# A change to a kernel

A Trainium2 kernel in raw Bass. Each change is traced through the code before it is run; then its result is given, and at the end why.

## The inputs

From the reference program:

~~~python
D_MODEL = 2048
BATCH = 1
SEQ = 128
DEPTH = 1
DEC_BATCH = 1
DEC_SEQ = 512
PAST_LEN = 128
GRID_W = 64
N_HEADS = 12
HEAD_DIM = 128
D_ATTN = N_HEADS * HEAD_DIM
D_SSM = 512
SSM_GROUP = 16
N_GROUPS = D_SSM // SSM_GROUP
STATE_DIM = 64
D_MIX = D_ATTN + D_SSM
D_IN = 3 * D_ATTN + D_SSM
WIN_H = 8
WIN_W = 16
Q_COL_BLOCK = 16
K_COL_BLOCK = 32
N_COL_BLOCKS = GRID_W // Q_COL_BLOCK
CTX_Q_BLOCK = 128
N_EXPERTS = 16
EXPERT_FF = 1024
CAPACITY_FACTOR = 2
EPS = 1e-6
NEG_INF = -1e30
kernel_name = "hymba_natten_s5_ec_diffusion_step"
~~~

The reference program's inputs, by name, type and shape:

~~~text
x_prompt: float32 [1, 128, 2048]
x_sample: float32 [1, 512, 2048]
cache_k: float32 [1, 1, 128, 12, 128]
cache_v: float32 [1, 1, 128, 12, 128]
state_ssm_re: float32 [1, 1, 2, 32, 64]
state_ssm_im: float32 [1, 1, 2, 32, 64]
c: float32 [1, 2048]
c_ctx: float32 [2048]
w_ada: float32 [1, 2048, 12288]
b_ada: float32 [1, 12288]
norm1_g: float32 [1, 2048]
norm2_g: float32 [1, 2048]
w_in: float32 [1, 2048, 5120]
q_norm_g: float32 [1, 128]
k_norm_g: float32 [1, 128]
rel_pos_bias: float32 [1, 12, 15, 31]
ssm_a_re: float32 [1, 2, 32, 64]
ssm_a_im: float32 [1, 2, 32, 64]
ssm_log_dt: float32 [1, 2, 32]
ssm_b_re: float32 [1, 2, 32, 64, 16]
ssm_b_im: float32 [1, 2, 32, 64, 16]
ssm_c_re: float32 [1, 2, 32, 16, 64]
ssm_c_im: float32 [1, 2, 32, 16, 64]
ssm_d: float32 [1, 512]
w_glu: float32 [1, 512, 512]
b_glu: float32 [1, 512]
w_out: float32 [1, 2048, 2048]
w_router: float32 [1, 2048, 16]
w_expert_gate: float32 [1, 16, 2048, 1024]
w_expert_up: float32 [1, 16, 2048, 1024]
w_expert_down: float32 [1, 16, 1024, 2048]
~~~

## The kernel

This version passes the check below. Parts that the changes do not touch are left out, as marked.

~~~python
from contextlib import ExitStack, contextmanager
import math
import numpy as np
import concourse.bass as bass
from concourse import mybir
F32 = mybir.dt.float32
U32 = mybir.dt.uint32
ALU = mybir.AluOpType
ACT = mybir.ActivationFunctionType
AX = mybir.AxisListType.X
P = 128
D = 2048
KT = D // P
N_CTX = 128
N_LAT = 512
TOK = N_CTX + N_LAT
TT = TOK // P
GRID_W = 64
ROWS = N_LAT // GRID_W
HEADS = 12
HD = 128
D_ATTN = HEADS * HD
D_SSM = 512
STATE = 64
SSM_C = 16
MIX_T = (D_ATTN + D_SSM) // P
CHUNKS_M = D_SSM // P
QS = 4
EXPERTS = 16
FF = 1024
CAP_L = 2 * N_LAT // EXPERTS
CAP_C = 2 * N_CTX // EXPERTS
SLOTS = CAP_L + CAP_C
EPS = 1e-6
NEG = -1e30
RPB_W = 31
RPB_H = 15
SPAN = 7 * RPB_W + 32 + 16
RPB_PAD = 16
SEG = 32
NSEG = N_LAT // SEG
BANK = 512
ADA_MIX = 2 * D // BANK
assert ADA_MIX // 2 == TT - 1, "a tile of x after every two pieces"
ADA_LATE = 4 * D // (8 * CHUNKS_M)
KEY_START = [0, 64, 192, 256]
VARIANT = [0, 1, 1, 2]
BIAS_OFF = [16, 8, 0]
START = 12
RING_SLOTS = 8
class Chain:
    def __init__(self, eng, sem):
        self.eng, self.sem, self.base, self.k = eng, sem, 0, 0
    def mark(self, ins):
        ins.then_inc(self.sem, 1)
        self.k += 1
    def wait(self):
        self.eng.wait_ge(self.sem, self.base + self.k)
    def link(self, ins):
        self.mark(ins)
        self.wait()
    @contextmanager
    def body(self, i, per):
        start, self.base, self.k = self.base + self.k, self.base + self.k + i * per, 0
        yield
        assert self.k == per, (self.k, per)
        self.base, self.k = start, 0
    def passed(self, n):
        self.base = self.base + n
def trunk_step(nc, t, out):
    ctx = ExitStack()
    with ctx:
        def sb(name, shape, dt=F32):
            return ctx.enter_context(nc.sbuf_tensor(name, shape, dt))
        free = []
        def sem(name):
            return ctx.enter_context(nc.semaphore(name))
        def free_sem(name, start=START):
            s = sem(name)
            free.append((s, start))
            return s
        def apart(eng):
            eng.sem_inc(s_steps, 1)
        mod_d = nc.dram_tensor("mod_rows", (2, 6 * D), F32, kind="Internal").ap()
        h2_d = nc.dram_tensor("h2_rows", (TOK, D), F32, kind="Internal").ap()
        PS = ctx.enter_context(nc.psum_tensor("PS", [P, 8 * BANK], F32))
        def bank(b, n=BANK, at=0):
            return PS[:, b * BANK + at:b * BANK + at + n]
        consts = sb("consts", [P, 352])
# ... lines 90 to 111 left out
        def at(start):
            used[0] = start
        def take(n, parts=P):
            a = used[0]
            used[0] += n
            assert used[0] <= 31880, used[0]
            return work[0:parts, a:a + n]
# ... lines 119 to 121 left out
        BT = take(2048).rearrange("p (m d c l) -> p m (d c l)", m=4, d=2, c=2)
        CT = take(3072).rearrange("p (m d c l) -> p m d c l", m=4, d=2, c=3)
# ... lines 124 to 208 left out
        RING = RING_SLOTS
        w_ring = [work[:, i * 4096:(i + 1) * 4096] for i in range(RING - 1)] + [hT_[:, 6144:6144 + 4096]]
        gate2 = mixT_[0:SLOTS, 0:D]
        xs = [mixT_[0:SLOTS, D * (1 + i):D * (2 + i)] for i in range(2)]
        y_e = [mixT_[0:SLOTS, D * (3 + i):D * (4 + i)] for i in range(2)]
        xsT = [hT_[:, i * 1280:(i + 1) * 1280].rearrange("p (k s) -> p k s", k=KT) for i in range(2)]
        act_g = hT_[:, 2560:2560 + 8 * SLOTS]
        actT = [hT_[:, 3200 + i * 640:3840 + i * 640].rearrange("p (k s) -> p k s", k=8) for i in range(2)]
        s_eps = sem("s_eps")
        s_xsum = sem("s_xsum")
# ... lines 219 to 323 left out
        s_gate2 = sem("s_gate2")
        s_w = [sem(f"s_w{i}") for i in range(RING)]
        s_row = sem("s_row")
        s_row_to = sem("s_row_to")
        s_gath = [sem(f"s_gath{i}") for i in range(2)]
        s_xsT = sem("s_xsT")
        s_xsev = sem("s_xsev")
        s_used = free_sem("s_used")
        s_sg = sem("s_sg")
        s_hh = free_sem("s_hh")
        s_ye = free_sem("s_ye")
        s_scat = sem("s_scat")
        s_added = free_sem("s_added")
        s_cload = sem("s_cload")
        s_xss = sem("s_xss")
        s_finm = free_sem("s_finm")
        s_fin = sem("s_fin")
        s_dve = sem("s_dve")
        s_pool = sem("s_pool")
        s_biased = sem("s_biased")
        s_rsum = sem("s_rsum")
        s_rstd = sem("s_rstd")
        s_h2m = sem("s_h2m")
        y_out, new_k, new_v, st_re, st_im = (out[n] for n in ("y", "new_k", "new_v", "st_re", "st_im"))
        w_in_v = t["w_in"].rearrange("(k p) n -> p k n", p=P)
        w_ada_v = t["w_ada"].rearrange("(k p) n -> p k n", p=P)
        w_out_v = t["w_out"].rearrange("(k p) n -> p k n", p=P)
        w_gate_v = t["w_gate"].rearrange("e (p k) n -> p e k n", p=P)
        w_up_v = t["w_up"].rearrange("e (p k) n -> p e k n", p=P)
        w_down_v = t["w_down"].rearrange("e (k p) n -> p e k n", p=P)
        def done_gate_up(e):
            return 8 if isinstance(e, int) and e == 0 else 12 * e + 4
        def windows(a):
            if a == 4:
                return [(64, TT - 1, 0, P)]
            first = KEY_START[a]
            if first % P == 0:
                local = [(64, first // P, 0, P), (64 + P, first // P + 1, 0, P)]
            else:
                return [(0, first // P, 64, P), (P, first // P + 1, 0, P), (64 + 256, None, 0, P),
                        (2 * P, first // P + 2, 0, 64)]
            return local + [(64 + 256, None, 0, P)]
        def more_heads(g):
            return not isinstance(g, int) or g < HEADS - 1
        def heads_in_turn(eng, step):
            step(0, 0, 0, None)
            with eng.Fori(0, HEADS // 2 - 1) as i:
                step(2 * i + 1, 1, i, 2 * i)
                step(2 * i + 2, 0, i + 1, 2 * i + 1)
            step(HEADS - 1, 1, HEADS // 2 - 1, HEADS - 2)
            step(None, 0, None, HEADS - 1)
        block = ctx.enter_context(nc.Block())
        @block.sync
        def _(sp):
            for s, n in free:
                sp.sem_inc(s, n)
            sp.dma_start(consts[:, :], t["consts"]).then_inc(s_const, 16)
            with sp.Fori(0, ADA_MIX // 2) as i:
                for s in range(2):
                    n = 2 * i + s
                    sp.wait_ge(s_ada_mm, START + n - 1)
                    apart(sp)
                    sp.wait_ge(s_mod, START + n - 1)
                    apart(sp)
                    sp.dma_start(w_ada_ring[s], w_ada_v[:, :, bass.ds(n * BANK, BANK)]).then_inc(s_ada[s], 16)
                    sp.dma_start(b_ada_ring[s], t["b_ada"][:, bass.ds(n * BANK, BANK)].to_broadcast([2, BANK]))\
                        .then_inc(s_ada[s], 16)
            for s in range(2):
# ... lines 392 to 397 left out
            sp.wait_ge(s_tab, 1)
            with sp.Fori(0, CHUNKS_M) as m:
                sp.wait_ge(s_u, START + m)
                apart(sp)
# ... lines 402 to 410 left out
            def head_weights(h, s):
                for j in range(3):
                    sp.dma_start(w_qkv[s][:, :, j, :], w_in_v[:, :, bass.ds(h * P + j * D_ATTN, P)])\
                        .then_inc(s_wqkv[s], 16)
            def head_cache(h, s):
                sp.dma_start(kc_in[s], t["cache_k"][:, bass.ds(h * P, P)]).then_inc(s_cache[s], 16)
                sp.dma_start(vc[s], t["cache_v"][:, bass.ds(h * P, P)]).then_inc(s_cache[s], 16)
# ... lines 418 to 427 left out
            head_cache(1, 1)
            with sp.Fori(1, HEADS // 2) as i:
                for s in range(2):
                    h = 2 * i + s
# ... lines 432 to 444 left out
            for n in range(4):
                s = n % 2
                if n >= 2:
                    sp.wait_ge(s_omm, START + 5 * (n - 1))
                sp.dma_start(w_out_ring[s], w_out_v[:, :, n * BANK:(n + 1) * BANK]).then_inc(s_wout[s], 16)
                if n == 0:
                    sp.dma_start(x1, t["x"].rearrange("(t p) d -> p t d", p=P)).then_inc(s_xre, 16)
                if n >= 2:
                    sp.wait_ge(s_x1, START + 5 * (n - 1))
                for c in range(2):
                    sp.dma_start(gate1[s][:, c, :], mod_d[1 - c:2 - c, 2 * D + n * BANK:2 * D + (n + 1) * BANK]
                                 .to_broadcast([P, BANK])).then_inc(s_g1[s], 16)
            sp.wait_ge(s_pv, START + 5 * HEADS)
            sp.wait_ge(s_o, START + 5 * HEADS)
            for s in range(2):
                sp.wait_ge(s_kvout[s], 32 + 32 * (HEADS // 2))
            for dst, part in ((scale2, 4), (shift2, 3)):
                for c in range(2):
                    sp.dma_start(dst[:, c, :], mod_d[1 - c:2 - c, part * D:(part + 1) * D].to_broadcast([P, D]))\
                        .then_inc(s_n2load, 16)
            sp.dma_start(norm2, t["norm2"].to_broadcast([P, D])).then_inc(s_n2load, 16)
            sp.dma_start(w_r, t["w_router"].rearrange("(k p) e -> p k e", p=P)).then_inc(s_n2load, 16)
            def piece(e, j, r):
                dst = w_ring[r % RING]
                if j < 8:
                    src = (w_gate_v, w_up_v)[j % 2][:, bass.ds(e, 1), 4 * (j // 2):4 * (j // 2) + 4, :]
                    dst = dst.rearrange("p (k n) -> p k n", k=4)
                else:
                    src = w_down_v[:, bass.ds(e, 1), 2 * (j - 8):2 * (j - 8) + 2, :]
                    dst = dst.rearrange("p (k n) -> p k n", k=2)
                sp.dma_start(dst, src.rearrange("p e k n -> p (e k) n")).then_inc(s_w[r % RING], 16)
            sp.wait_ge(s_omm, START + 5 * 4)
            for j in range(4):
                piece(0, j, j)
            sp.wait_ge(s_x1, START + 5 * 4)
            sp.wait_ge(s_h2, TT)
            piece(0, 4, 4)
            piece(0, 5, 5)
            sp.wait_ge(s_slot, 1)
            piece(0, 6, 6)
            sp.wait_ge(s_x1out, 16 * TT)
            piece(0, 7, 7)
            def next_piece(e, j, r, before):
                sp.wait_ge(s_used, START + before + r - RING + 1)
                apart(sp)
                piece(e, j, r)
            with sp.Fori(0, EXPERTS // 2 - 1) as i:
                for s in range(2):
                    for j in range(8):
                        next_piece(2 * i + 1 + s, j, 8 + 12 * s + j, 24 * i)
                    for j in range(8, 12):
                        next_piece(2 * i + s, j, 8 + 12 * s + j, 24 * i)
            last = 24 * (EXPERTS // 2 - 1)
            for j in range(8):
                next_piece(EXPERTS - 1, j, 8 + j, last)
            for j in range(8, 12):
                next_piece(EXPERTS - 2, j, 8 + j, last)
            for j in range(8, 12):
                next_piece(EXPERTS - 1, j, 12 + j, last)
            sp.wait_ge(s_scat, 16 * EXPERTS)
        @block.scalar
        def _(act):
            act.dma_start(x_in, t["x"][0:P, :]).then_inc(s_x, 16)
            act.dma_start(crow, t["c_rows"]).then_inc(s_small, 16)
            for name, r, n in (("b_glu", 0, 4), ("ssm_d", 4, 4), ("norm1", 8, 16), ("q_norm", 24, 1), ("k_norm", 25, 1)):
                act.dma_start(prow[r:r + n, :], t[name]).then_inc(s_small, 16)
            act.dma_start(ldt, t["log_dt"]).then_inc(s_rows, 16)
            for dst, name in ((r_are, "a_re"), (r_aim, "a_im"), (r_h0r, "h0_re"), (r_h0i, "h0_im")):
                act.dma_start(dst, t[name]).then_inc(s_rows, 16)
            act.wait_ge(s_bzero, 2)
            for c, name in enumerate(("b_re", "b_im")):
                v = bexp[:, c, :].rearrange("p (t g e) -> p t g e", t=32, g=2)
                for g in range(2):
                    src = t[name].rearrange("(r g) p c -> g p r c", g=2)[g]
                    act.dma_start(v[64 * g:64 * g + 64, :, g, :], src).then_inc(s_bload, 16)
            for c, name in enumerate(("c_re", "c_im")):
                v = cexp[:, c, :].rearrange("p (t l) -> p t l", t=8)
                for q in range(QS):
                    for g in range(2):
                        src = t[name].rearrange("(m q g) c p -> q g c m p", q=QS, g=2)[q, g]
                        row = 32 * q + 16 * g
                        act.dma_start(v[row:row + 16, :, 64 * g:64 * g + 64], src).then_inc(s_cload, 16)
            act.wait_ge(s_pt, 1)
            act.wait_ge(s_pcol, 1)
            act.activation(cT[:, :], bank(0, 32, 32), ACT.Silu).then_inc(s_ct, 1)
            act.wait_ge(s_rows, 80)
            act.activation(r_tmp[0][:, 0:2], ldt, ACT.Exp).then_inc(s_ract, 1)
# ... lines 532 to 536 left out
            def x_sums(i):
                act.wait_ge(s_x, 16 * (i + 1))
                act.wait_ge(s_xt, START + 4 * i)
                act.activation(x_n, x_in, ACT.Square, accum_out=small[:, 0:1]).then_inc(s_xsum, 1)
                act.wait_ge(s_xsum, i + 1)
                act.wait_ge(s_eps, 1)
                act.activation(small[:, 1:2], small[:, 0:1], ACT.Sqrt, bias=eps[:, :], scale=1 / D).then_inc(s_xss, 1)
            def x_turned(i):
                for b in range(4):
                    act.wait_ge(s_xt, START + 4 * i + b + 1)
                    act.activation(hT[:, 4 * b:4 * b + 4, bass.ds(i * P, P)], bank(4 + b).rearrange("p (k t) -> p k t", k=4),
                                   ACT.Copy).then_inc(s_xev, 1)
            x_sums(0)
            x_turned(0)
            with act.Fori(0, ADA_MIX // 2) as i:
                act.wait_ge(s_xn, START + i + 1)
                act.dma_start(x_in, t["x"][bass.ds(i * P + P, P), :]).then_inc(s_x, 16)
                x_sums(i + 1)
                for s in range(2):
                    act.wait_ge(s_mod, START + 2 * i + s + 1)
                    act.dma_start(mod_d[:, bass.ds((2 * i + s) * BANK, BANK)], mod_ring[s]).then_inc(s_modout[s], 16)
                x_turned(i + 1)
            for n in range(4):
# ... lines 560 to 576 left out
            def context_phases(m, j):
                act.wait_ge(s_table, 8 * m + j + 1)
                act.activation(rot[j % 3][:, :, N_LAT:TOK], rot[j % 3][:, :, 0:N_CTX], ACT.Copy).then_inc(s_rot, 1)
            act.wait_ge(s_tab, 1)
            with act.Fori(0, CHUNKS_M) as m:
                act.wait_ge(s_y, START + 8 * m)
                act.wait_ge(s_back, START + 8 * m)
# ... lines 584 to 588 left out
                for dst, src in ((E2m, E2), (E1m, E1)):
                    src = src.rearrange("p c (d m q) s -> p (c d) m (q s)", d=2, m=4)[:, :, bass.ds(m, 1), :]
                    one.append((dst.rearrange("p c d q s -> p (c d) (q s)"), src.rearrange("p a m n -> p a (m n)")))
                for n, which in enumerate((0, 5, 6)):
                    src = lanev[:, which, :].rearrange("p (d m q) -> p d m q", d=2, m=4)[:, :, bass.ds(m, 1), :]
                    one.append((lanem[:, n], src.rearrange("p d m q -> p d (m q)")))
# ... lines 595 to 627 left out
            def slot(g, gs, k):
                if g is None:
                    return
                if k < 5:
                    n, b = 5 * g + k, (gs + k) % 2
                    act.wait_ge(s_mx, START + n + 1)
                    act.wait_ge(s_pT, START + n - 1)
                    w = 3 * P if k < 4 else P
                    act.activation(probs[b][:, 64:64 + w], bank(6, w), ACT.Exp, bias=small[:, 2 + b:3 + b],
                                   accum_out=small[:, 4 + b:5 + b]).then_inc(s_ex, 1)
                if 1 <= k < 6:
# ... lines 639 to 642 left out
                    if w == 4 * P:
                        act.activation(probsT_half[64:P, 0:P], bank(7, P)[64:P, :], ACT.Copy)
                        act.activation(probsT_half[0:64, P:2 * P], bank(7, P, 3 * P)[0:64, :], ACT.Copy)
                        act.activation(probsT[:, 0:2 * P], bank(7, 2 * P, P), ACT.Copy).then_inc(s_pTev, 1)
                    else:
                        act.activation(probsT[:, 0:w], bank(7, w), ACT.Copy).then_inc(s_pTev, 1)
            def root(h, which):
                act.wait_ge(s_ss, START + 2 * h + which + 1)
                act.activation(rstd, bank(4, TOK), ACT.Sqrt, bias=eps[:, :], scale=1 / HD).then_inc(s_root, 1)
            def step(h, s, pair, g):
                gs = 1 - s
                if h is None:
                    for k in range(7):
                        slot(g, gs, k)
                    return
                slot(g, gs, 0)
                slot(g, gs, 1)
# ... lines 660 to 688 left out
            heads_in_turn(act, step)
            with act.Fori(0, 2) as i:
                for s in range(2):
                    n = 2 * i + s
                    for tt in range(TT):
                        act.wait_ge(s_x1, START + 5 * n + tt + 1)
                        act.wait_ge(s_ss2, START + 5 * n + tt)
                        act.activation(junk, x1[:, tt, bass.ds(n * BANK, BANK)], ACT.Square,
                                       accum_out=ssq[:, tt, bass.ds(n, 1)]).then_inc(s_ss2, 1)
            for tt in range(TT):
# ... lines 699 to 704 left out
                for b in range(4):
                    act.wait_ge(s_h2T, 4 * tt + b + 1)
                    if tt >= 2:
                        act.wait_ge(s_logit, tt - 1)
                    act.activation(h2T[tt % 2][:, 4 * b:4 * b + 4, :], bank(b).rearrange("p (k t) -> p k t", k=4), ACT.Copy)\
                        .then_inc(s_h2Tev, 1)
                act.wait_ge(s_nmx, tt + 1)
                act.activation(aff[:, tt, :], bank(4 + tt % 2, 16), ACT.Exp, bias=stat[:, tt, 2:3],
                               accum_out=stat[:, tt, 3:4]).then_inc(s_eaff, 1)
            act.wait_ge(s_h2out[0], 48)
            act.wait_ge(s_h2out[1], 32)
            act.wait_ge(s_logit, TT)
            act.dma_start(gate2[0:CAP_L, :], mod_d[1:2, 5 * D:6 * D].to_broadcast([CAP_L, D])).then_inc(s_gate2, 16)
            act.dma_start(gate2[CAP_L:SLOTS, :], mod_d[0:1, 5 * D:6 * D].to_broadcast([CAP_C, D])).then_inc(s_gate2, 16)
            def tokens_out(e, s):
                for b in range(4):
                    act.wait_ge(s_xsT, 4 * e + b + 1)
                    act.activation(xsT[s][:, 4 * b:4 * b + 4, :].rearrange("p k s -> p (k s)"),
                                   bank(7, 4 * SLOTS), ACT.Copy).then_inc(s_xsev, 1)
            def hidden(e):
                act.wait_ge(s_used, START + done_gate_up(e))
                act.wait_ge(s_hh, START + 2 * e)
                act.activation(act_g[:, 0:6 * SLOTS], bank(0, 6 * SLOTS), ACT.Silu).then_inc(s_sg, 1)
                act.activation(act_g[:, 6 * SLOTS:8 * SLOTS], bank(1, 2 * SLOTS), ACT.Silu).then_inc(s_sg, 1)
            act.wait_ge(s_x1out, 16 * TT)
            tokens_out(0, 0)
            hidden(0)
            tokens_out(1, 1)
            with act.Fori(0, EXPERTS // 2 - 1) as i:
                for s in range(2):
                    hidden(2 * i + 1 + s)
                    tokens_out(2 * i + 2 + s, s)
            hidden(EXPERTS - 1)
        @block.tensor
        def _(pe):
            def turn(dst, src, parts=P):
                return pe.transpose(dst, src, ident[0:parts, 0:parts])
            pe.wait_ge(s_const, 16)
            pe.wait_ge(s_small, 96)
            turn(bank(0, 26), prow, 26)
            turn(bank(0, 32, 32), crow, 32).then_inc(s_pt, 1)
            pe.wait_ge(s_rows, 80)
            pe.wait_ge(s_rdve, 3)
            for n, src in enumerate((r_tmp[2], r_tmp[7], r_tmp[6], r_tmp[10], r_tmp[11], r_h0r, r_h0i)):
                last = turn(bank(1, 32, 32 * n), src, 32)
            last.then_inc(s_lane, 1)
            def turn_x(i):
                pe.wait_ge(s_xn, START + i + 1)
                pe.wait_ge(s_xev, START + 4 * i)
                for b in range(4):
                    for k in range(4):
                        last = turn(bank(4 + b, P, k * P), x_n[:, (4 * b + k) * P:(4 * b + k + 1) * P])
                    last.then_inc(s_xt, 1)
            turn_x(0)
            pe.wait_ge(s_ct, 1)
            with pe.Fori(0, ADA_MIX // 2) as i:
                for s in range(2):
                    pe.wait_ge(s_ada[s], 32 * (i + 1))
                    pe.wait_ge(s_mod, START + 2 * i + s - 1)
                    for k in range(KT):
                        last = pe.matmul(bank(2 + s)[0:2, :], cTv[:, :, k], w_ada_ring[s][:, k, :],
                                         start=(k == 0), stop=(k == KT - 1))
# ... lines 767 to 786 left out
            def bu(m, j):
                q, d = j // 2, j % 2
                pe.wait_ge(s_rmul, START + 8 * m + j)
                rows = slice(32 * q, 32 * q + 32)
                for c in range(2):
                    for col, n in ((0, N_LAT), (N_LAT, N_CTX)):
                        last = pe.matmul(bank(2 * c, n, col), BTm[rows, d, c, :], uT[rows, d, col:col + n],
                                         start=True, stop=True)
                last.then_inc(s_bu, 1)
            def y(m, j):
                q, d = j // 2, j % 2
                pe.wait_ge(s_back, START + 8 * m + j + 1)
                pe.wait_ge(s_backp, START + 8 * m + j + 1)
                if j == 0:
                    pe.wait_ge(s_yu, START + m)
                for col, n in ((0, N_LAT), (N_LAT, N_CTX)):
                    for x, kind in enumerate((0, 1, 2, 2)):
                        last = pe.matmul(bank(4, n, col)[32 * q:32 * q + 32, :], CTm[:, d, kind, 32 * q:32 * q + 32],
                                         back[:, x, col:col + n], start=(d == 0 and x == 0), stop=(d == 1 and x == 3))
                last.then_inc(s_y, 1)
            def late_rows(m, j):
                pe.wait_ge(s_late[j % 2], 32 * (4 * m + j // 2 + 1))
                pe.wait_ge(s_late_row, START + 8 * m + j - 1)
                dst = bank(6 + j % 2, ADA_LATE)[0:2, :]
                for k in range(KT):
                    pe.matmul(dst, cTv[:, :, k], w_late[j % 2][:, k, :], start=(k == 0), stop=False)
                pe.matmul(dst, ones[0:1, 0:2], b_late[j % 2], start=False, stop=True).then_inc(s_late_mm, 1)
            with pe.Fori(0, CHUNKS_M) as m:
                pe.wait_ge(s_wu, 16 * (m + 1))
                pe.wait_ge(s_uev, START + 2 * m)
# ... lines 817 to 848 left out
            def slot(g, gs, k):
                if g is None:
                    return
                if k < 5:
                    n = 5 * g + k
# ... lines 854 to 859 left out
                    if k < 4:
                        pe.matmul(bank(6, 256), q, kT[gs][:, KEY_START[k]:KEY_START[k] + 256], start=True, stop=True)
                        pe.matmul(bank(6, P, 256), q, kcT[gs], start=True, stop=True).then_inc(s_sc, 1)
                    else:
                        pe.matmul(bank(6, P), q, kT[gs][:, N_LAT:TOK], start=True, stop=True).then_inc(s_sc, 1)
                if 1 <= k < 6:
                    n = 5 * g + k - 1
                    pe.wait_ge(s_pn, n + 1)
                    pe.wait_ge(s_pTev, START + n)
                    for x, (col, _, _, _) in enumerate(windows(k - 1)):
                        last = turn(bank(7, P, x * P), probs[(gs + k - 1) % 2][:, col:col + P])
                    last.then_inc(s_pT, 1)
                if 2 <= k:
                    a, n = k - 2, 5 * g + k - 2
                    pe.wait_ge(s_pTev, START + n + 1)
                    pe.wait_ge(s_o, START + n)
                    if a == 0 and more_heads(g):
                        pe.wait_ge(s_root, START + 2 * g + 3)
                    if a == 3 and more_heads(g):
                        pe.wait_ge(s_root, START + 2 * g + 4)
                    if a == 4 and more_heads(g):
                        pe.wait_ge(s_knev, START + g + 2)
                    dst = bank(5, P)
                    ws = windows(a)
                    for x, (_, tile, lo, hi) in enumerate(ws):
                        v = vc[gs] if tile is None else vS[gs][:, tile, :]
                        if len(ws) < 4:
                            p = probsT[:, x * P:(x + 1) * P]
                        else:
                            p = {0: probsT_half[:, 0:P], 1: probsT[:, 0:P], 2: probsT[:, P:2 * P],
                                 3: probsT_half[:, P:2 * P]}[x]
# ... lines 891 to 893 left out
            def values(h, s, tile):
                if tile == 0:
                    pe.wait_ge(s_qn, h + 1)
                for k in range(KT):
                    last = pe.matmul(bank(2 * s, P, tile * P), hT[:, k, tile * P:(tile + 1) * P], w_qkv[s][:, k, 2, :],
                                     start=(k == 0), stop=(k == KT - 1))
                if tile >= 3:
                    last.then_inc(s_vmm, 1)
            def step(h, s, pair, g):
                gs = 1 - s
                if h is None:
                    for k in range(7):
                        slot(g, gs, k)
                    return
                pe.wait_ge(s_wqkv[s], 48 * (pair + 1))
                pe.wait_ge(s_kn, START + h)
                def part(which, dst, col, n, ks):
                    for k in ks:
                        last = pe.matmul(bank(dst, n, col), w_qkv[s][:, k, which, :], hT[:, k, col:col + n],
                                         start=(k == 0), stop=(k == KT - 1))
                    return last
                part(0, 2 * s, 0, N_LAT, range(0, KT // 2))
                slot(g, gs, 0)
# ... lines 917 to 928 left out
                for col, n in ((0, N_LAT), (N_LAT, N_CTX)):
                    last = pe.matmul(bank(4, n, col), ones, sq[0][:, col:col + n], start=True, stop=True)
                last.then_inc(s_ss, 1)
                slot(g, gs, 2)
# ... lines 933 to 940 left out
                for col, n in ((0, N_LAT), (N_LAT, N_CTX)):
                    last = pe.matmul(bank(4, n, col), ones, sq[1][:, col:col + n], start=True, stop=True)
                last.then_inc(s_ss, 1)
                values(h, s, 2)
# ... lines 945 to 954 left out
            pe.wait_ge(s_o, START + 5 * HEADS)
            with pe.Fori(0, 2) as i:
                for s in range(2):
                    pe.wait_ge(s_wout[s], 16 * (i + 1))
# ... lines 959 to 969 left out
                    if tt:
                        pe.wait_ge(s_h2Tev, 4 * (tt - 1) + b + 1)
                    for k in range(4):
                        last = turn(bank(b, P, k * P), h2[tt % 2][:, (4 * b + k) * P:(4 * b + k + 1) * P])
                    last.then_inc(s_h2T, 1)
                if tt >= 2:
                    pe.wait_ge(s_aff, tt - 1)
                for b in range(4):
                    pe.wait_ge(s_h2Tev, 4 * tt + b + 1)
                    for k in range(4 * b, 4 * b + 4):
                        last = pe.matmul(bank(4 + tt % 2, 16), h2T[tt % 2][:, k, :], w_r[:, k, :], start=(k == 0),
                                         stop=(k == KT - 1))
                last.then_inc(s_logit, 1)
            for tt in range(TT):
                pe.wait_ge(s_aff, tt + 1)
                dst = bank(6, P, P * tt) if tt < 4 else bank(7, P)
                last = turn(dst[0:EXPERTS, :], aff[:, tt, :])
            last.then_inc(s_affT, 1)
            pe.wait_ge(s_top, 1)
            turn(bank(0, 16)[0:SLOTS, :], top_v, 16)
            turn(bank(0, 16, 16)[0:SLOTS, :], top_f, 16).then_inc(s_topT, 1)
            def turn_four(e, s, b):
                pe.wait_ge(s_xsev, 4 * e + b)
                for k in range(4 * b, 4 * b + 4):
                    last = turn(bank(7, SLOTS, (k - 4 * b) * SLOTS), xs[s][:, k::KT], SLOTS)
                last.then_inc(s_xsT, 1)
            def hidden_at(u, f):
                return bank(2 * u, SLOTS, f * SLOTS) if f < 6 else bank(1, SLOTS, (2 * u + f - 6) * SLOTS)
            def landed(r, rounds):
                pe.wait_ge(s_w[r % RING], 16 * (rounds + r // RING + 1))
            def gate_up(e, s, r0, rounds):
                pe.wait_ge(s_xsev, 4 * e + 4)
                pe.wait_ge(s_hh, START + 2 * e)
                for j in range(8):
                    landed(r0 + j, rounds)
                    u = j % 2
                    w = w_ring[(r0 + j) % RING].rearrange("p (k n) -> p k n", k=4)
                    for k in range(4 * (j // 2), 4 * (j // 2) + 4):
                        for f in range(8):
                            opens = k == 0 and (f == 0 or (f == 6 and u == 0))
                            for h in range(2):
                                last = pe.matmul(hidden_at(u, f)[64 * h:64 * h + 64, :],
                                                 w[:, k % 4, f * P + 64 * h:f * P + 64 * h + 64], xsT[s][:, k, :],
                                                 start=opens, stop=(k == KT - 1), skip_group_check=True)
                    last.then_inc(s_used, 1)
            def down(e, s, r0, rounds, tokens):
                pe.wait_ge(s_hh, START + 2 * e + 2)
                pe.wait_ge(s_ye, START + 4 * e)
                for j in range(4):
                    landed(r0 + j, rounds)
                    w = w_ring[(r0 + j) % RING].rearrange("p (k n) -> p k n", k=2)
                    for k in range(2):
                        for c in range(4):
                            last = pe.matmul(bank(3 + c)[0:SLOTS, :], actT[s][:, 2 * j + k, :],
                                             w[:, k, c * BANK:(c + 1) * BANK],
                                             start=(j == 0 and k == 0), stop=(j == 3 and k == 1))
                    last.then_inc(s_used, 1)
                    if tokens is not None:
                        if j == 0:
                            pe.wait_ge(s_gath[tokens[1]], tokens[2])
                        turn_four(tokens[0], tokens[1], j)
            for e in range(2):
                pe.wait_ge(s_gath[e], 16)
                for b in range(4):
                    turn_four(e, e, b)
                if e == 0:
                    gate_up(0, 0, 0, 0)
            with pe.Fori(0, EXPERTS // 2 - 1) as i:
                for s in range(2):
                    gate_up(2 * i + 1 + s, 1 - s, 8 + 12 * s, 3 * i)
                    down(2 * i + s, s, 16 + 12 * s, 3 * i, (2 * i + 2 + s, s, 16 * (i + 2)))
            last_round = 3 * (EXPERTS // 2 - 1)
            gate_up(EXPERTS - 1, 1, 8, last_round)
            down(EXPERTS - 2, 0, 16, last_round, None)
            down(EXPERTS - 1, 1, 20, last_round, None)
        @block.vector
        def _(dve):
            ch = Chain(dve, s_dve)
            TT_, TS_, STT = dve.tensor_tensor, dve.tensor_scalar, dve.scalar_tensor_tensor
            dve.wait_ge(s_pt, 1)
            dve.tensor_copy(pcol[:, :], bank(0, 26)).then_inc(s_pcol, 1)
            dve.wait_ge(s_pcol, 1)
            ch.link(TS_(q_gain[:, :], q_gain_raw, HD ** -0.5, None, ALU.mult))
            dve.memset(eps[:, :], EPS).then_inc(s_eps, 1)
            dve.wait_ge(s_rows, 80)
            dve.wait_ge(s_ract, 1)
            r = r_tmp
            for half in range(2):
                cols = slice(64 * half, 64 * half + 64)
                dt = r[0][:, half:half + 1]
                ch.mark(TS_(r[3][:, cols], r_aim[:, cols], dt, None, ALU.mult))
                last = TS_(r[1][:, cols], r_are[:, cols], dt, None, ALU.mult)
                if half == 0:
                    ch.mark(last)
            last.then_inc(s_rdve, 1)
            ch.wait()
            MAGIC = 1.5 * 2.0 ** 23
            C1 = 6.28125
            C2 = float(np.float32(np.floor((2 * math.pi - C1) * 2 ** 21) / 2 ** 21))
            C3 = 2 * math.pi - C1 - C2
            ch.link(TS_(r[5], r[3], 1 / (2 * math.pi), MAGIC, ALU.mult, ALU.add))
            ch.link(TS_(r[5], r[5], MAGIC, None, ALU.subtract))
            ch.link(STT(r[4], r[5], -C1, r[3], ALU.mult, ALU.add))
            ch.link(STT(r[4], r[5], -C2, r[4], ALU.mult, ALU.add))
            ch.link(STT(r[4], r[5], -C3, r[4], ALU.mult, ALU.add))
# ... lines 1075 to 1082 left out
            ch.link(TT_(r[13], r_aim, r_aim, ALU.mult))
            ch.mark(TS_(r[8], r[8], 1.0, None, ALU.subtract))
            ch.link(TT_(r[12], r[12], r[13], ALU.add))
            ch.mark(dve.reciprocal(r[12], r[12]))
# ... lines 1087 to 1096 left out
            def x_norm(i):
                dve.wait_ge(s_xss, i + 1)
                ch.link(dve.reciprocal(small[:, 9:10], small[:, 1:2]))
                TS_(x_n, x_in, small[:, 9:10], None, ALU.mult).then_inc(s_xn, 1)
            x_norm(0)
            with dve.Fori(0, ADA_MIX // 2) as i, ch.body(i, 1):
                x_norm(i + 1)
                for s in range(2):
# ... lines 1105 to 1121 left out
            def rotate_in(m, j):
                dve.wait_ge(s_rot, 8 * m + j + 1)
                dve.wait_ge(s_bu, 8 * m + j + 1)
                R = rot[j % 3]
                for x, (src, ph) in enumerate(((0, 0), (2, 1), (2, 0), (0, 1))):
                    last = TT_(prod[j % 2][:, x], bank(src, TOK), R[:, ph], ALU.mult)
                last.then_inc(s_rmul, 1)
# ... lines 1129 to 1142 left out
            def rotate_back(m, j):
# ... lines 1144 to 1147 left out
                dve.wait_ge(s_y, START + n)
                for x, (c, ph) in enumerate(((0, 0), (1, 1))):
                    for sl in ((slice(0, TOK),) if d == 0 else (slice(0, N_LAT), slice(N_LAT, TOK))):
                        dst = back[:, x, sl] if d == 0 else back[:, x, sl][:, ::-1]
                        last = TT_(dst, gsc[:, c, sl], rot[j % 3][:, ph, sl], ALU.mult)
                last.then_inc(s_back, 1)
                dve.wait_ge(s_back, START + n + 1)
                dve.wait_ge(s_backp, START + n + 1)
                at_ = TOK - 1 if d == 0 else N_LAT
                ch.mark(TT_(finm[:, 0, d, q:q + 1], back[:, 0, at_:at_ + 1], back[:, 1, at_:at_ + 1], ALU.subtract))
                TT_(finm[:, 1, d, q:q + 1], back[:, 2, at_:at_ + 1], back[:, 3, at_:at_ + 1], ALU.add).then_inc(s_finm, 1)
            with dve.Fori(0, CHUNKS_M) as m, ch.body(m, 18):
                dve.wait_ge(s_smcopy, 7 * (m + 1))
                dve.wait_ge(s_uev, START + 2 * (m + 1))
# ... lines 1162 to 1191 left out
            def slot(g, gs, k):
                if g is None:
                    return
                if k < 5:
# ... lines 1196 to 1198 left out
                    if k < 4:
                        dve.wait_ge(s_biasm, START + g + 1)
                        TT_(bank(6, 256), bank(6, 256), biasm[gs][:, VARIANT[k], :], ALU.add).then_inc(s_biased, 1)
                        dve.wait_ge(s_biased, 4 * g + k + 1)
                    dve.tensor_reduce(small[:, 2 + b:3 + b], bank(6, w), AX, ALU.max, negate=True).then_inc(s_mx, 1)
                if k >= 2:
                    a, n = k - 2, 5 * g + k - 2
# ... lines 1206 to 1214 left out
            def normed(h, s, which, dst, src, gain, done):
                dve.wait_ge(s_root, START + 2 * h + which + 1)
                dve.reciprocal(rstd, rstd).then_inc(s_rstd, 1)
                dve.wait_ge(s_rstd, 2 * h + which + 1)
                STT(dst, bank(src, TOK), gain, rstd, ALU.mult, ALU.mult).then_inc(done, 1)
# ... lines 1220 to 1250 left out
            def norm(tt):
                c = 0 if tt < 4 else 1
                dve.wait_ge(s_nroot, tt + 1)
                ch.link(dve.reciprocal(stat[:, tt, 1:2], stat[:, tt, 5:6]))
                if tt >= 2:
                    dve.wait_ge(s_h2out[tt % 2], 16 * (tt // 2))
                    dve.wait_ge(s_h2T, 4 * (tt - 1))
                STT(h2[tt % 2], x1[:, tt, :], stat[:, tt, 1:2], scale2[:, c, :], ALU.mult, ALU.mult).then_inc(s_h2m, 1)
            def route(tt):
                dve.wait_ge(s_logit, tt + 1)
                dve.tensor_reduce(stat[:, tt, 2:3], bank(4 + tt % 2, 16), AX, ALU.max, negate=True).then_inc(s_nmx, 1)
                dve.wait_ge(s_eaff, tt + 1)
                ch.link(dve.reciprocal(stat[:, tt, 4:5], stat[:, tt, 3:4]))
                TS_(aff[:, tt, :], aff[:, tt, :], stat[:, tt, 4:5], None, ALU.mult).then_inc(s_aff, 1)
            for tt in range(TT + 1):
                if tt < TT:
# ... lines 1267 to 1287 left out
            ch.mark(dve.tensor_copy(slot_gate, bank(0, 16)[0:SLOTS, :]))
            dve.tensor_copy(slot_row, bank(0, 16, 16)[0:SLOTS, :]).then_inc(s_slot, 1)
            ch.wait()
            dve.wait_ge(s_gate2, 32)
            def hidden(e, s):
                dve.wait_ge(s_used, START + done_gate_up(e))
                dst = actT[s].rearrange("p k s -> p (k s)")
                dve.wait_ge(s_sg, 2 * e + 1)
                TT_(dst[:, 0:6 * SLOTS], bank(2, 6 * SLOTS), act_g[:, 0:6 * SLOTS], ALU.mult).then_inc(s_hh, 1)
                dve.wait_ge(s_sg, 2 * e + 2)
                TT_(dst[:, 6 * SLOTS:8 * SLOTS], bank(1, 2 * SLOTS, 2 * SLOTS), act_g[:, 6 * SLOTS:8 * SLOTS], ALU.mult)\
                    .then_inc(s_hh, 1)
            def result(e, s):
                dve.wait_ge(s_added, START + e)
                dve.wait_ge(s_used, START + 12 * e + (20 if not isinstance(e, int) or e < EXPERTS - 1 else 12))
                for j in range(4):
                    cols = slice(j * BANK, (j + 1) * BANK)
                    STT(y_e[s][:, cols], bank(3 + j)[0:SLOTS, :], slot_gate[:, bass.ds(e, 1)], gate2[:, cols],
                        ALU.mult, ALU.mult).then_inc(s_ye, 1)
            hidden(0, 0)
            with dve.Fori(0, EXPERTS // 2 - 1) as i:
# ... lines 1309 to 1315 left out
        def _(pool):
            ch = Chain(pool, s_pool)
            TT_ = pool.tensor_tensor
            pool.memset(mixT_[:, 4096:4096 + 2048], 0.0).then_inc(s_bzero, 1)
            pool.memset(cexp.rearrange("p c n -> p (c n)"), 0.0).then_inc(s_bzero, 1)
            def complex_product(re, im, a, b, scratch):
                t0, t1 = scratch
                ch.mark(TT_(t0, a[0], b[0], ALU.mult))
                ch.link(TT_(t1, a[1], b[1], ALU.mult))
                ch.link(TT_(re, t0, t1, ALU.subtract))
                ch.mark(TT_(t0, a[0], b[1], ALU.mult))
                ch.link(TT_(t1, a[1], b[0], ALU.mult))
                ch.link(TT_(im, t0, t1, ALU.add))
            pool.wait_ge(s_bload, 64)
            pool.wait_ge(s_pcol, 2)
            def spread(x):
                return x.rearrange("p (t n) -> p t n", t=32)
# ... lines 1333 to 1357 left out
            def table(m, j):
# ... lines 1359 to 1364 left out
                R = rot[j % 3]
                e1 = [E1m[:, c, d, q, :].unsqueeze(2).to_broadcast([P, NSEG, SEG]) for c in range(2)]
                e2 = [E2m[:, c, d, q, :].unsqueeze(1).to_broadcast([P, NSEG, SEG]) for c in range(2)]
                def grid(x):
                    return x[:, 0:N_LAT].rearrange("p (a s) -> p a s", a=NSEG)
# ... lines 1370 to 1379 left out
            def add_parts(m, j):
                n = 8 * m + j
                pool.wait_ge(s_rmul, START + n + 1)
                apart(pool)
                pool.wait_ge(s_scan, START + n)
                apart(pool)
                pr = prod[j % 2]
                ch.mark(TT_(rin[:, 0], pr[:, 0], pr[:, 1], ALU.add))
                TT_(rin[:, 1], pr[:, 2], pr[:, 3], ALU.subtract).then_inc(s_radd, 1)
# ... lines 1389 to 1436 left out
            for tt in range(TT):
                pool.wait_ge(s_h2m, tt + 1)
                apart(pool)
                TT_(h2[tt % 2], h2[tt % 2], shift2[:, 0 if tt < 4 else 1, :], ALU.add).then_inc(s_h2, 1)
            def rows_of(e):
                return slot_row[:, e:e + 1] if isinstance(e, int) else slot_row[:, bass.ds(e, 1)]
            def gather(e, s):
                if not isinstance(e, int) or e > 1:
                    pool.wait_ge(s_xsT, 4 * e - 4)
                    apart(pool)
                pool.tensor_copy(row_from[s], rows_of(e)).then_inc(s_row, 1)
                pool.wait_ge(s_row, e + 1)
                apart(pool)
                pool.indirect_dma_start(xs[s], None, h2_d, bass.IndirectOffsetOnAxis(ap=row_from[s], axis=0))\
                    .then_inc(s_gath[s], 16)
            def scatter(e, s):
                if not isinstance(e, int) or e > 0:
                    pool.wait_ge(s_scat, 16 * e)
                    apart(pool)
                pool.sem_inc(s_added, 1)
                pool.tensor_copy(row_to[s], rows_of(e)).then_inc(s_row_to, 1)
                pool.wait_ge(s_row_to, e + 1)
                apart(pool)
                pool.wait_ge(s_ye, START + 4 * e + 4)
                apart(pool)
                pool.indirect_dma_start(y_out, bass.IndirectOffsetOnAxis(ap=row_to[s], axis=0), y_e[s], None,
                                        compute_op=ALU.add).then_inc(s_scat, 16)
# ... lines 1464 to 1475 left out
            scatter(EXPERTS - 1, 1)
            pool.wait_ge(s_scat, 16 * EXPERTS)
def kernel(**inputs):
    import numpy as _np
# ... lines 1480 to 1508 left out
    t = {n: nc.dram_tensor(f"in_{n}", v.shape, _mybir.dt.from_np(v.dtype), kind="ExternalInput").ap()
         for n, v in arrays.items()}
    shapes = {"y": (TOK, D), "new_k": (P, D_ATTN), "new_v": (P, D_ATTN), "st_re": (32, P), "st_im": (32, P)}
    out = {n: nc.dram_tensor(f"out_{n}", s, F32, kind="ExternalOutput").ap() for n, s in shapes.items()}
# ... lines 1513 to 1520 left out
~~~

## The check

Each version is built for the chip and then run in the instruction-level simulator with its race detector on. The run must end, and the outputs must be finite and agree with the reference within bounds. A version can fail by a data race, a semaphore race, a deadlock, NaN or inf, wrong values, a read of memory that it has not written, or a refusal by the build. The simulator fills memory that was never written with NaN and refuses most reads of bytes that still belong to an earlier tile.

## Change 1, to the kernel above

~~~diff
--- before.py
+++ after.py
@@ -351,8 +351,12 @@
         w_gate_v = t["w_gate"].rearrange("e (p k) n -> p e k n", p=P)
         w_up_v = t["w_up"].rearrange("e (p k) n -> p e k n", p=P)
         w_down_v = t["w_down"].rearrange("e (k p) n -> p e k n", p=P)
+        ORDER = [0, 8, 1, 2, 9, 3, 4, 10, 5, 6, 11, 7]
+        USED = [0, 2, 1, 3, 5, 4, 6, 8, 7, 9, 11, 10]
+        def used_up_to(r):
+            return r + 1 if r < 8 else r - (r - 8) % 12 + USED[(r - 8) % 12] + 1
         def done_gate_up(e):
-            return 8 if isinstance(e, int) and e == 0 else 12 * e + 4
+            return 8 if isinstance(e, int) and e == 0 else 12 * e + 7
         def windows(a):
             if a == 4:
                 return [(64, TT - 1, 0, P)]
@@ -485,20 +489,16 @@
             sp.wait_ge(s_x1out, 16 * TT)
             piece(0, 7, 7)
             def next_piece(e, j, r, before):
-                sp.wait_ge(s_used, START + before + r - RING + 1)
+                sp.wait_ge(s_used, START + before + used_up_to(r - RING))
                 apart(sp)
                 piece(e, j, r)
+            for q, j in enumerate(ORDER):
+                next_piece(1 if j < 8 else 0, j, 8 + q, 0)
             with sp.Fori(0, EXPERTS // 2 - 1) as i:
                 for s in range(2):
-                    for j in range(8):
-                        next_piece(2 * i + 1 + s, j, 8 + 12 * s + j, 24 * i)
-                    for j in range(8, 12):
-                        next_piece(2 * i + s, j, 8 + 12 * s + j, 24 * i)
+                    for q, j in enumerate(ORDER):
+                        next_piece(2 * i + 2 + s - j // 8, j, 20 + 12 * s + q, 24 * i)
             last = 24 * (EXPERTS // 2 - 1)
-            for j in range(8):
-                next_piece(EXPERTS - 1, j, 8 + j, last)
-            for j in range(8, 12):
-                next_piece(EXPERTS - 2, j, 8 + j, last)
             for j in range(8, 12):
                 next_piece(EXPERTS - 1, j, 12 + j, last)
             sp.wait_ge(s_scat, 16 * EXPERTS)
@@ -997,51 +997,58 @@
                 return bank(2 * u, SLOTS, f * SLOTS) if f < 6 else bank(1, SLOTS, (2 * u + f - 6) * SLOTS)
             def landed(r, rounds):
                 pe.wait_ge(s_w[r % RING], 16 * (rounds + r // RING + 1))
-            def gate_up(e, s, r0, rounds):
+            def gate_up(s, j, r, rounds):
+                landed(r, rounds)
+                u = j % 2
+                w = w_ring[r % RING].rearrange("p (k n) -> p k n", k=4)
+                for k in range(4 * (j // 2), 4 * (j // 2) + 4):
+                    for f in range(8):
+                        opens = k == 0 and (f == 0 or (f == 6 and u == 0))
+                        for h in range(2):
+                            last = pe.matmul(hidden_at(u, f)[64 * h:64 * h + 64, :],
+                                             w[:, k % 4, f * P + 64 * h:f * P + 64 * h + 64], xsT[s][:, k, :],
+                                             start=opens, stop=(k == KT - 1), skip_group_check=True)
+                last.then_inc(s_used, 1)
+            def down(e, s, k, r, rounds):
+                if k % 2 == 0:
+                    landed(r, rounds)
+                w = w_ring[r % RING].rearrange("p (k n) -> p k n", k=2)
+                for c in range(4):
+                    if k == 0:
+                        pe.wait_ge(s_ye, START + 4 * (e - 1) + c + 1)
+                    last = pe.matmul(bank(3 + c)[0:SLOTS, :], actT[s][:, k, :], w[:, k % 2, c * BANK:(c + 1) * BANK],
+                                     start=(k == 0), stop=(k == 7))
+                if k % 2 == 1:
+                    last.then_inc(s_used, 1)
+            def expert(e, s, r0, rounds, tokens):
                 pe.wait_ge(s_xsev, 4 * e + 4)
                 pe.wait_ge(s_hh, START + 2 * e)
                 for j in range(8):
-                    landed(r0 + j, rounds)
-                    u = j % 2
-                    w = w_ring[(r0 + j) % RING].rearrange("p (k n) -> p k n", k=4)
-                    for k in range(4 * (j // 2), 4 * (j // 2) + 4):
-                        for f in range(8):
-                            opens = k == 0 and (f == 0 or (f == 6 and u == 0))
-                            for h in range(2):
-                                last = pe.matmul(hidden_at(u, f)[64 * h:64 * h + 64, :],
-                                                 w[:, k % 4, f * P + 64 * h:f * P + 64 * h + 64], xsT[s][:, k, :],
-                                                 start=opens, stop=(k == KT - 1), skip_group_check=True)
-                    last.then_inc(s_used, 1)
-            def down(e, s, r0, rounds, tokens):
-                pe.wait_ge(s_hh, START + 2 * e + 2)
-                pe.wait_ge(s_ye, START + 4 * e)
-                for j in range(4):
-                    landed(r0 + j, rounds)
-                    w = w_ring[(r0 + j) % RING].rearrange("p (k n) -> p k n", k=2)
-                    for k in range(2):
-                        for c in range(4):
-                            last = pe.matmul(bank(3 + c)[0:SLOTS, :], actT[s][:, 2 * j + k, :],
-                                             w[:, k, c * BANK:(c + 1) * BANK],
-                                             start=(j == 0 and k == 0), stop=(j == 3 and k == 1))
-                    last.then_inc(s_used, 1)
-                    if tokens is not None:
-                        if j == 0:
-                            pe.wait_ge(s_gath[tokens[1]], tokens[2])
-                        turn_four(tokens[0], tokens[1], j)
+                    gate_up(s, j, r0 + ORDER.index(j), rounds)
+                    down(e - 1, 1 - s, j, r0 + ORDER.index(8 + j // 2), rounds)
+                    if tokens is not None and j % 2 == 1:
+                        if j == 1:
+                            pe.wait_ge(s_gath[1 - s], tokens)
+                        turn_four(e + 1, 1 - s, j // 2)
             for e in range(2):
                 pe.wait_ge(s_gath[e], 16)
                 for b in range(4):
                     turn_four(e, e, b)
                 if e == 0:
-                    gate_up(0, 0, 0, 0)
-            with pe.Fori(0, EXPERTS // 2 - 1) as i:
-                for s in range(2):
-                    gate_up(2 * i + 1 + s, 1 - s, 8 + 12 * s, 3 * i)
-                    down(2 * i + s, s, 16 + 12 * s, 3 * i, (2 * i + 2 + s, s, 16 * (i + 2)))
-            last_round = 3 * (EXPERTS // 2 - 1)
-            gate_up(EXPERTS - 1, 1, 8, last_round)
-            down(EXPERTS - 2, 0, 16, last_round, None)
-            down(EXPERTS - 1, 1, 20, last_round, None)
+                    for j in range(8):
+                        if j == 0:
+                            pe.wait_ge(s_xsev, 4)
+                        gate_up(0, j, j, 0)
+            expert(1, 1, 8, 0, 32)
+            with pe.Fori(0, EXPERTS // 2 - 2) as i:
+                expert(2 * i + 2, 0, 20, 3 * i, 16 * (i + 2))
+                expert(2 * i + 3, 1, 32, 3 * i, 16 * (i + 3))
+            rounds = 3 * (EXPERTS // 2 - 2)
+            expert(EXPERTS - 2, 0, 20, rounds, 16 * (EXPERTS // 2))
+            expert(EXPERTS - 1, 1, 32, rounds, None)
+            pe.wait_ge(s_hh, START + 2 * EXPERTS)
+            for k in range(8):
+                down(EXPERTS - 1, 1, k, 44 + k // 2, rounds)
         @block.vector
         def _(dve):
             ch = Chain(dve, s_dve)
~~~

### Trace

1. Hunks in order.
 - Hunk 1 adds `ORDER`, `USED` and `used_up_to`, and moves `done_gate_up` from 12e+4 to 12e+7. Readers of `done_gate_up` are `hidden` on ACT and on DVE, both through `s_used`.
 - Hunk 2 reorders the SP weight stream (`w_ring`, `s_w`), interleaving gate/up pieces of expert e with down pieces of e-1. The ring-slot wait becomes `used_up_to(r - RING)`.
 - Hunk 3 rewrites PE. `gate_up` and `down` now handle one piece and one k, and `expert` interleaves them with `turn_four` for expert e+1. Banks: 0-2 gate/up, 3-6 down, 7 transposes. Semaphores: `s_w`, `s_used`, `s_ye`, `s_hh`, `s_xsev`, `s_gath`, `s_xsT`.
 - No hunk touches ACT, DVE or Pool text; they change only through `done_gate_up`.

2. Are the tables consistent? The PE order of `s_used` increments inside one expert is g0, g1, d8, g2, g3, d9, g4, g5, d10, g6, g7, d11, since `down` increments at odd k only. The positions in `ORDER` are piece 0 at q0, 8 at q1, 1 at q2, 2 at q3, 9 at q4, 3 at q5, 4 at q6, 10 at q7, 5 at q8, 6 at q9, 11 at q10, 7 at q11. Their increment indices are 0,2,1,3,5,4,6,8,7,9,11,10, which is `USED` exactly. g7 is the eleventh increment, so gate/up of e is done at 8+12(e-1)+11 = 12e+7, as written.

3. Ring indices. The first explicit pass gives r = 8..19. In the loop, i=0, s=0 gives expert 2 at r = 20..31, and i=6, s=1 gives expert 15 at 32+q plus 144, global 176..187. The tail uses 12+j = 20..23 with `before` 168, global 188..191. PE reads r = 44..47 with rounds 18, and 44+144 = 188 agrees. `landed(20, 0)` wants slot 4 at 16*3, its third load (pieces 4, 12, 20). The first tail wait is `used_up_to(12)` = 12-4+5+1 = 14, plus 168: piece 180 is q4 of expert 15 and is released by that expert's sixth increment, 8+168+6 = 182 = 168+14. The stream is consistent.

4. Can the reordered ring starve PE? Piece r waits for piece r-8, whose release is at most one increment out of stream order. PE reaches that release with pieces no later than r-7. The ring alone closes no cycle.

5. `s_hh` waits: the old `down` had `pe.wait_ge(s_hh, START + 2 * e + 2)`, now gone. Does `down(e-1)` read `actT` early? `expert(e)` begins with `pe.wait_ge(s_hh, START + 2 * e)`, and `hidden` adds two per expert, so both halves for e-1 are in. The last `down` has its own wait, START+32. That removal is covered.

6. `s_ye`: `down(e)` at k=0 waits per bank for START+4(e-1)+c+1, which is the STT of `result(e-1)` that reads bank 3+c. For e=0 the value lies below START and passes. DVE may still read bank 4 while PE writes bank 3; the Trainium skill's PSUM page makes a collision a matter of the same bank and quadrant, so different banks are safe.

7. `s_gath`: `expert(1, 1, 8, 0, 32)` turns expert 2 from slot 0, whose second gather brings 32. In the loop, i=0 gives 32 for expert 3 in slot 1 and 48 for expert 4 in slot 0. Expert 14 waits 128 for gather 15. All counts match.

8. Where do the transposes now sit relative to ACT? Before, `turn_four` ran inside `down`, after the whole of `gate_up`. Now it runs at j = 1, 3, 5, 7 within the gate/up loop, and each starts with `pe.wait_ge(s_xsev, 4 * e + b)`. ACT supplies `s_xsev` in `tokens_out` only, one increment per b. The question is whether ACT can be in `tokens_out` at that time.

 ACT's program, in full:
 `tokens_out(0, 0)`, `hidden(0)`, `tokens_out(1, 1)`, then in the loop `hidden(2 * i + 1 + s)` followed by `tokens_out(2 * i + 2 + s, s)`.
 So `hidden(1)` precedes `tokens_out(2, 0)`, and its first line is `act.wait_ge(s_used, START + done_gate_up(e))`, that is START+19.

9. The run by hand. PE transposes expert 0 and executes gate/up of expert 0: `s_used` is START+8. ACT passes `hidden(0)` at START+8 and runs `tokens_out(1, 1)`, so `s_xsev` is 8. PE enters `expert(1, 1, 8, 0, 32)`:
 - Entry waits: `s_xsev` 8 met, `s_hh` START+2 met.
 - j=0: g0, count START+9; down k=0, no increment.
 - j=1: g1, START+10; down k=1, START+11; `s_gath[0]` 32 arrives, since `gather` for expert 2 needs only `s_xsT` 4; `turn_four(2, 0, 0)` waits `s_xsev` 8, met, and `s_xsT` becomes 9.
 - j=2: g2, START+12; k=2.
 - j=3: g3, START+13; down k=3, START+14; `turn_four(2, 0, 1)` waits `s_xsev` >= 9.
 The ninth increment of `s_xsev` comes from `tokens_out(2, 0)` with b=0. ACT stands before it in `hidden(1)`, waiting for START+19. The count is START+14, and the five missing increments (g4, g5, d10, g6, g7) all come after the PE wait.

10. Does anything loosen that circle? `s_xsev` is a plain `sem` with no START offset, and its entry check for expert 1, 4*1+4 = 8, confirms it holds 8 there. The ACT order is printed from `act.wait_ge(s_x1out, 16 * TT)` to `hidden(EXPERTS - 1)`. The PSUM page gives ScalarE a strict FIFO, and the TensorE page lets only weight loads move ahead, while the MATMULs behind the wait stay in program order. DVE `hidden(1, ...)` waits for the same START+19 and cannot help. The circle is shut.

11. Does something fail sooner? Up to j=3 of expert 1, the banks in use (0-2, 3-6, 7) are guarded as in steps 5 and 6; bank 7's first group was emptied by `tokens_out(1)`, per `s_xsev` 8. `xsT[0]` is not rewritten before the stall. The omitted DVE loop lines do not enter the circle.

12. Weighing: the weight stream, `s_used` numbering, `s_hh`, `s_ye` and `s_gath` hold up. The certain fault is in expert 1: PE needs ACT to empty bank 7 for expert 2's tokens, while ACT needs PE to finish expert 1's gate/up first. It does not depend on timing, so the run should stop there in deadlock.

Verdict before the run: it deadlocks (chance of passing: 3 in 100).

### Result

The version deadlocked.

~~~text
DeadlockException: Deadlock detected!
simulate(): machine quiescent with 40 timeline(s) still parked — deadlock:
  core 0 I-467: parked on SemWait { wait: SyncWait { sync_type: semaphore, id: 232, ant_name: Some("s_used"), wait_mode: sem_ge_reg, wait_value: None, wait_reg: Some("SP_tmp_464") }, receive_overhead_ns: 0 }
  core 0 I-4723: parked on SemWait { wait: SyncWait { sync_type: semaphore, id: 231, ant_name: Some("s_xsev"), wait_mode: sem_ge_imm, wait_value: Some(9), wait_reg: None }, receive_overhead_ns: 29 }
  core 0 I-9293: parked on SemWait { wait: SyncWait { sync_type: semaphore, id: 235, ant_name: Some("s_ye"), wait_mode: sem_ge_reg, wait_value: None, wait_reg: Some("Pool_tmp_9290") }, receive_overhead_ns: 8 }
[cut]
~~~

## Trying a fix

Steps 8 to 10 found it: I-4723 is PE's `turn_four(2, 0, 1)` waiting for `s_xsev` 9, which `tokens_out(2, 0)`, behind `hidden(1)`, must supply. ACT has to run `tokens_out` of expert e+1 before `hidden(e)`; moving the transposes on PE would undo the interleaving.

~~~diff
--- before.py
+++ after.py
@@ -733,6 +733,6 @@
             with act.Fori(0, EXPERTS // 2 - 1) as i:
                 for s in range(2):
+                    tokens_out(2 * i + 2 + s, s)
                     hidden(2 * i + 1 + s)
-                    tokens_out(2 * i + 2 + s, s)
             hidden(EXPERTS - 1)
         @block.tensor
~~~

ACT now empties bank 7 at each of the four `turn_four` calls, so PE reaches START+19 and `hidden(1)` follows. `xsT[0]` stays guarded: `hidden(0)` still precedes `tokens_out(2, 0)`, and likewise for each later pair. `tokens_out` ends with expert 15 and the closing `hidden` is unchanged. The risk is a second fault behind the stall, in the left-out DVE and Pool loops; their likely order fits the printed waits, so a pass is expected. Chance of passing: 89 in 100.

The patched version passed the check.

The pass confirms the cycle; the patched version was not run on a chip. The patch cures it by reordering two ACT calls. It gives up starting `hidden(e)` at 12e+7 for experts 1 to 14: the last `tokens_out` group comes after d11. "has to" and "would undo the interleaving" are too strong: with `turn_four` after `expert`'s j loop, another place to mend by the printed lines (not run), gate/up and down stay interleaved. The Pool and DVE order remains a guess.

## Why change 1 failed

The deciding rule, that a wait must not precede its own cause around a circle, comes from the code. Before the change, `turn_four` ran in `down`, after all of `gate_up(1)`, when `s_used` had reached the START+16 that `hidden(1)` then required. With ScalarE strictly FIFO and matmuls in program order per the skill pages, a chip would hang too (not run).

The trace in hindsight. The forecast was right, and by the true cause: steps 8 to 10 decide it, and step 9's counts recompute.

Step 6 is false in one detail: for e=0 "the value lies below START". START+4(e-1)+c+1 gives START-3 to START, so at c=3 it equals START; the wait still passes.

The failing run leaves steps 2 to 7 beyond expert 1 untested; the patched version, which keeps those lines, settles them as far as the simulator's check goes. The circle itself rests on printed lines. Step 9's arrival of `s_gath[0]` at 32 also depends on Pool's order of gathers and scatters, which is left out; the message bears it out, since PE is parked past that wait. Step 8's list of ACT's program "in full" omits the closing `hidden(EXPERTS - 1)`, which changes nothing.

To carry over. When work that waits on another engine is moved earlier, check that the other engine's program order serves it before waiting for anything that now comes after it; here, `tokens_out` stood behind a `hidden` that needed the whole gate/up.
